# A change to a kernel

A Trainium2 kernel in Tile. Each change is traced through the code before it is run; then its result is given, and at the end why.

## The inputs

From the reference program:

~~~python
D_MODEL = 1024
BATCH = 1
SEQ = 512
DEPTH = 1
DEC_BATCH = 8
DEC_SEQ = 4
PAST_LEN = 512
PAGE_SIZE = 128
N_HEADS = 16
HEAD_DIM = D_MODEL // N_HEADS
N_KV_HEADS = 4
GROUP = N_HEADS // N_KV_HEADS
KV_WIDTH = N_KV_HEADS * HEAD_DIM
L_CMP = 32
L_SLC = 64
N_SEL = 16
WINDOW = 512
N_BRANCH = 3
CMP_HIDDEN = 2 * HEAD_DIM
C_CONV = D_MODEL // 2
CONV_W = 31
D_FFN = -(-(8 * D_MODEL) // (3 * 256)) * 256
Q_WIDTH = N_HEADS * HEAD_DIM
N_IN = Q_WIDTH + 6 * KV_WIDTH + N_HEADS * N_BRANCH + 2 * C_CONV + 2 * D_MODEL
SPLITS = (Q_WIDTH,
          Q_WIDTH + 6 * KV_WIDTH,
          Q_WIDTH + 6 * KV_WIDTH + N_HEADS * N_BRANCH,
          Q_WIDTH + 6 * KV_WIDTH + N_HEADS * N_BRANCH + 2 * C_CONV)
ATTN_SCALE = HEAD_DIM ** -0.5
SLC_Q_BLOCK = 64
WIN_Q_BLOCK = 128
EPS = 1e-6
FORCE_BONUS = 1e4
NEG_SCORE = -1e9
kernel_name = 'nsa_conformer_hybrid_step'
_drawn_inputs = setup_inputs
def setup_inputs(seed: int = 0) -> dict:
    key = jax.random.key(seed)
    ks = jax.random.split(key, 24)
    def nrm(k, shape, scale=1.0):
        return jax.random.normal(k, shape, jnp.float32) * scale
    n_pages = PAST_LEN // PAGE_SIZE
    n_used = DEC_BATCH * n_pages
    n_pool = n_used + (n_used + 3) // 4
    wb = min(WINDOW, PAST_LEN)
    page_table = jax.random.permutation(ks[5], n_pool)[:n_used].reshape(DEC_BATCH, n_pages).astype(jnp.int32)
    return {
        'x_prompt': nrm(ks[0], (BATCH, SEQ, D_MODEL)),
        'x_sample': nrm(ks[1], (DEC_BATCH, DEC_SEQ, D_MODEL)),
        'cache_kv': nrm(ks[2], (DEPTH, n_pool, PAGE_SIZE, 4, N_KV_HEADS, HEAD_DIM)),
        'state_win': nrm(ks[3], (DEPTH, DEC_BATCH, wb, 2, N_KV_HEADS, HEAD_DIM)),
        'state_conv': nrm(ks[4], (DEPTH, DEC_BATCH, CONV_W - 1, C_CONV), 0.5),
        'page_table': page_table,
        'c_prompt': nrm(ks[6], (BATCH, D_MODEL)),
        'c_sample': nrm(ks[7], (DEC_BATCH, D_MODEL)),
        'w_ada': nrm(ks[8], (DEPTH, D_MODEL, 6 * D_MODEL), 0.5 * D_MODEL ** -0.5),
        'b_ada': nrm(ks[9], (DEPTH, 6 * D_MODEL), 0.01),
        'norm_gain': 1.0 + nrm(ks[10], (DEPTH, 4, D_MODEL), 0.02),
        'w_in': nrm(ks[11], (DEPTH, D_MODEL, N_IN), D_MODEL ** -0.5),
        'w_cmp1': nrm(ks[12], (DEPTH, 2, L_CMP * HEAD_DIM, CMP_HIDDEN), (L_CMP * HEAD_DIM) ** -0.5),
        'b_cmp1': nrm(ks[13], (DEPTH, 2, CMP_HIDDEN), 0.01),
        'w_cmp2': nrm(ks[14], (DEPTH, 2, CMP_HIDDEN, HEAD_DIM), CMP_HIDDEN ** -0.5),
        'w_dw': nrm(ks[15], (DEPTH, CONV_W, C_CONV), CONV_W ** -0.5),
        'b_dw': nrm(ks[16], (DEPTH, C_CONV), 0.01),
        'ln_conv_g': 1.0 + nrm(ks[17], (DEPTH, C_CONV), 0.02),
        'ln_conv_b': nrm(ks[18], (DEPTH, C_CONV), 0.01),
        'w_pw2': nrm(ks[19], (DEPTH, C_CONV, D_MODEL), C_CONV ** -0.5),
        'w_out': nrm(ks[20], (DEPTH, D_MODEL, D_MODEL), D_MODEL ** -0.5),
        'w_ffn_in': nrm(ks[21], (DEPTH, D_MODEL, 2 * D_FFN), D_MODEL ** -0.5),
        'w_ffn_out': nrm(ks[22], (DEPTH, D_FFN, D_MODEL), D_FFN ** -0.5),
    }
def setup_inputs(seed=0):
    import zlib
    import numpy as np
    out = dict(_drawn_inputs(seed))
    spreads = {}
    factors = {'b_ada': 3.577,
     'norm_gain': 2.695,
     'b_cmp1': 8.0,
     'b_dw': 8.0,
     'ln_conv_g': 8.0,
     'ln_conv_b': 8.0}
    for name, (base, spread) in spreads.items():
        noise = np.random.default_rng([zlib.crc32(name.encode()), seed]).standard_normal(out[name].shape)
        drawn = base * np.exp(spread * noise) if base else spread * noise
        out[name] = jnp.asarray(drawn.astype(out[name].dtype))
    for name, factor in factors.items():
        out[name] = (out[name] * factor).astype(out[name].dtype)
    return out
~~~

## The kernel

This version passes the check below. Parts that the changes do not touch are left out, as marked.

~~~python
import heapq
import math
from collections import deque
from contextlib import ExitStack
import concourse.bass as bass
import concourse.tile as tile
from concourse import mybir
from concourse._compat import with_exitstack
import concourse._compat as _compat
def _warn_once_fixed(msg, *args, **kwargs):
    pass
_compat.warn_once_per_call_stack = _warn_once_fixed
_compat.log.warn_once_per_call_stack = _warn_once_fixed
try:
    import concourse.bass as _b
    _b.log.warn_once_per_call_stack = _warn_once_fixed
except Exception:
    pass
F32 = mybir.dt.float32
F32R = mybir.dt.float32r
I32 = mybir.dt.int32
AF = mybir.ActivationFunctionType
OP = mybir.AluOpType
AX = mybir.AxisListType
PSUM = bass.MemoryType.PSUM
T = 544
HT = 272
TP = 512
NS = 32
NEG = -1e30
EPS = 1e-6
C_ID, C_ONE, C_TRI, C_MC, C_MN, C_MW, C_PC, C_MT, C_MB, C_END = 0, 128, 256, 384, 448, 704, 708, 710, 714, 716
V_BADA, V_G, V_DW, V_BDW, V_LG, V_LB, V_B1, V_W2, V_END = 0, 48, 80, 204, 208, 212, 216, 218, 346
STREAM = [("ada", i, k) for i in range(3) for k in range(8)]
# ... lines 35 to 37 left out
FIRST = {}
for _n, _e in enumerate(STREAM):
    FIRST.setdefault(_e[0] + str(_e[1]), _n)
FO_K = ((0, 8), (8, 8), (16, 6))
NG = 3
TA = 234.464
GL = (75.197, 71.425, 76.887, 69.607)
def at(g, x):
    t = TA + 14 + sum(GL[:g])
    return t + x * GL[g] / 10 if x <= 10 else t + GL[g] + (x - 10) * 6.4
TO = at(3, 10.345)
NF = 12
KEEP = at(3, 12) + 0.1
KEPT = (5, 6, 7)
LN = 164
XT = 50
TS = TO + 48 + 6 * NF
SLOT = 1.51
TG = TS + SLOT * (7 * (22 - NF // 2) + 2)
def fo_entry(ft, kg):
    return (ft // 4 * 3 + kg) * 4 + ft % 4
# ... lines 59 to 82 left out
RING = _plan()
WHEN = {e[1:]: e[0] for e in RING}
KV_ORDER = [0, 1, 2, 4, 3, 5]
@with_exitstack
def body(ctx, tc, xT, cT, cst, sel, vecs, b1row, wall, w1, pool_rows, kwin, vwin, convst, ptab,
# ... lines 88 to 91 left out
    def ev(t, f, *a):
        count[0] += 1
        heapq.heappush(heap, (t, count[0], f, a))
    def spawn(t, gen):
        def step():
            try:
                n = next(gen)
            except StopIteration:
                return
            assert n >= t
            ev(n, step)
        ev(t, step)
    def run_until(t):
        while heap and heap[0][0] < t:
            _, _, f, a = heapq.heappop(heap)
            f(*a)
    def run():
        while heap:
            _, _, f, a = heapq.heappop(heap)
            f(*a)
    cons = ctx.enter_context(tc.tile_pool(name="cons", bufs=1))
    wp = ctx.enter_context(tc.tile_pool(name="wp", bufs=1))
    ps = ctx.enter_context(tc.tile_pool(name="ps", bufs=1, space=PSUM))
    def P_mm():
        return ps.tile([128, 512], F32, name="mm", tag="mm", bufs=2)
    def P_big():
        return ps.tile([128, 2, 512], F32, name="big", tag="big", bufs=2)
    def P_sc():
        return P_big()[:, 0]
    def P_pt():
        return ps.tile([128, 512], F32, name="pt", tag="pt", bufs=1)
    def P_pv():
        return ps.tile([128, 512], F32, name="pv", tag="pv", bufs=1)
    def mm(out, lhsT, rhs, start, stop, **more):
        pe.matmul(out, lhsT, rhs, start=start, stop=stop, **more)
    def hi(dst, src, scale=1.0):
        act.activation(dst, src, AF.Copy, scale=scale)
    def lo(dst, src, h, eng=None):
        (eng or dve).tensor_sub(dst, src, h.bitcast(F32))
    mid = ExitStack()
    m2p = mid.enter_context(tc.tile_pool(name="m2p", bufs=1, side="right"))
    ho = ExitStack()
    hp = ho.enter_context(tc.tile_pool(name="hp", bufs=1, side="right"))
    cs_raw = hp.tile([128, 8, 9], F32, name="cs_raw")
    nc.sync.dma_start(cs_raw, cT.rearrange("p (k b) -> p k b", k=8))
    c = cons.tile([128, C_END], F32, name="c")
    vc = cons.tile([128, V_END], F32, name="vc")
    ident = c[:, C_ID:C_ID + 128]
    ones = c[:, C_ONE:C_ONE + 128]
    epst = cons.tile([128, 3], F32, name="epst")
    dve.memset(epst[:, 0:1], EPS * 1024)
    dve.memset(epst[:, 1:2], EPS * 512)
    NB = 3
    def is_raw(j):
        _, kind, n = RING[j]
        return kind in ("ada", "qs", "sf") or kind == "glu" and n < NG
# ... lines 148 to 164 left out
    def load_more(end=len(RING)):
        while rst["load"] < end:
            j = rst["load"]
            _, kind, n = RING[j]
            own = kind == "ada" and 15 < n < 32 and n % 2
            pl, tag, bufs = (xr, "xraw", 1) if own else (wp, "wraw", NB)
            if j < 4 + NG and j % 3:
                pl, tag, bufs = late_pools["araw"], "araw", 5
            if kind == "sf" and (n - NF) % 4 == 3:
                pl, tag, bufs = late_pools["sraw"], "sraw", 1
            if out[tag] == bufs:
                break
            out[tag] += 1
            rst["load"] = j + 1
            src, k = entry(j)
            raw = pl.tile([128, 1024], F32, name=tag, tag=tag, bufs=bufs)
            if j == 6 + NG:
                load_w1()
            nc.sync.dma_start(raw[:, :k], src)
            raws[j] = raw, k, tag
    def raw_done(*tags):
        for tag in tags:
            out[tag] -= 1
        load_more()
    def split_upto(i):
        while rst["split"] <= min(i, len(RING) - 1):
# ... lines 191 to 197 left out
            h, l = ((kp if own else wp).tile([128, 1024], F32R, name=w, tag=w, bufs=3 if own else 2) for w in ("wh", "wl"))
# ... lines 199 to 204 left out
    def take(kind, n):
        i = rst["use"]
        rst["use"] = i + 1
        assert RING[i][1:] == (kind, n), (RING[i], kind, n)
        if is_raw(i):
            return raws.pop(i)[::2]
        split_upto(i)
        j = i + 1
        while j < len(RING) and is_raw(j):
            j += 1
        if j - i <= NB - 1:
            split_upto(j)
        load_more()
        return splits.pop(i)
    def when(kind, n):
        return WHEN[kind, n]
    def zmm(psl, w, rh, rl, k0, nk, sl, start, stop):
        h, l = w
        for k in range(nk):
            mm(psl, h[:, k, :], rh[:, k0 + k, sl], start and k == 0, False)
            mm(psl, h[:, k, :], rl[:, k0 + k, sl], False, False)
        for k in range(nk):
            mm(psl, l[:, k, :], rh[:, k0 + k, sl], False, stop and k == nk - 1)
    def zhalf(kind, w, hf, rh, rl, nk, evac):
        p = P_mm()
        zmm(p[:, :HT], w, rh, rl, 0, nk, slice(hf * HT, hf * HT + HT), True, True)
        evac(p[:, :HT], hf)
    def ztile(kind, n, rh, rl, nk, evac):
        t = when(kind, n)
        def first():
            w = take(kind, n)
            zhalf(kind, w, 0, rh, rl, nk, evac)
            ev(t + 0.358 * nk, zhalf, kind, w, 1, rh, rl, nk, evac)
        ev(t, first)
    cs = hp.tile([128, 8, 32], F32, name="cs")
    dve.memset(cs, 0.0)
    adaT = cons.tile([128, 6, 8, 9], F32, name="adaT")
    ada_ps = {}
    selq = cons.tile([128, 32], F32, name="selq")
    seqs = selq[:, 0:9]
    def ada_product(p, k, raw):
        for q in range(4):
            mm(p[32 * q:32 * q + 32, 0:256], cs[:, k], raw[:, q * 256:q * 256 + 256], k == 0, k == 7)
    def ada_quarters(p):
        z = hp.tile([128, 256], F32, name="adaz", tag="adaz", bufs=2)
        act.activation(z, p[:, 0:256], AF.Copy)
        return z
    def ada_turned(z):
        p = P_pt()
        for a in range(2):
            ins = pe.transpose(p[:, a * 128:a * 128 + 128], z[:, a * 128:a * 128 + 128], ident).ins
        return ins, p[:, 0:256].rearrange("p (a q s) -> p a q s", a=2, q=4)[:, :, :, 0:9]
    def ada_bias(part):
        return vc[:, V_BADA + 8 * part:V_BADA + 8 * part + 8].rearrange("p (q a) -> p a q", a=2)
    def ada_first(qt, p, z):
        ins = pe.transpose(p[:, 128:256], z, ident).ins
        t = p[:, 128:256].rearrange("p (part a s) -> p part a s", part=2, a=2)[:, :, :, 0:9]
        bias = vc[:, V_BADA:V_BADA + 16].rearrange("p (part k) -> p part k", part=2)[:, :, 2 * qt:2 * qt + 2, None]
        dve.tensor_add(adaT[:, 0:2, 2 * qt:2 * qt + 2], t, bias.to_broadcast([128, 2, 2, 9]))
        return ins
    def ada_part(part, bank):
        def step(k):
            raw, tag = take("ada", 8 * part + k)
            if k == 0:
                ada_ps[part] = bank()
            ada_product(ada_ps[part], k, raw)
            raw_done(tag)
            split_upto(rst["use"])
            if k == 7:
                z = ada_quarters(ada_ps.pop(part))
                ev(when("ada", 8 * part + 7) + 4.968, turn, z)
        def turn(z):
            dve.tensor_add(adaT[:, part].rearrange("p (q a) b -> p a q b", a=2), ada_turned(z)[1],
                           ada_bias(part)[:, :, :, None].to_broadcast([128, 2, 4, 9]))
        for k in range(8):
            ev(when("ada", 8 * part + k), step, k)
    gains = vc[:, V_G:V_G + 32].rearrange("p (n k) -> p n k", n=4)
    def modulation(dst, part, gi, plus1):
        gb = gains[:, gi, :, None].to_broadcast([128, 8, 9])
        if plus1:
            dve.scalar_tensor_tensor(dst, adaT[:, part], 1.0, gb, op0=OP.add, op1=OP.mult)
        else:
            dve.tensor_mul(dst, adaT[:, part], gb)
    hS = hp.tile([128, 8, NS], F32, name="hS")
    hh = hp.tile([128, 8, T], F32R, name="hh", tag="hh")
    hl = hp.tile([128, 8, T], F32R, name="hl", tag="hl")
    RC = (0, 96, 176)
    def rstd_from(accs, dst, n_feat, tiles):
        nh = len(tiles)
        p = tiles[0]()
        for m, a in enumerate(accs):
            for j in range(3 * nh):
                o = j // 3 * HT + RC[j % 3]
                mm(p[0:96, j:j + 1], a[:, o:o + 96], ones[:, 0:1], m == 0 and j == 0,
                   m == len(accs) - 1 and j == 3 * nh - 1)
        r = cons.tile([96, 6], F32, name="rsT", tag="rsT", bufs=2)[:, :3 * nh]
        act.activation(r, p[0:96, 0:3 * nh], AF.Sqrt, bias=epst[0:96, 0:1] if n_feat == 1024 else epst[0:96, 1:2])
        dve.reciprocal(r, r)
        for h in range(nh):
            p = tiles[h]()
            for j, o in enumerate(RC):
                mm(p[:, o:o + 96], r[:, 3 * h + j:3 * h + j + 1].to_broadcast([96, 128]), ident[0:96, 0:96], True, True)
            if dst is None:
                return p[:, :HT]
            d = dst[h]
            act.activation(d, p[:, :HT], AF.Copy) if h == 0 else dve.tensor_copy(d, p[:, :HT])
    def norm_rows(pl, k, hf, x, rs, A, S, dst_h, dst_l, keep=None):
        n = HT if hf == 0 else HT - NS
        sl = slice(hf * HT, hf * HT + HT)
        xk, rk = x[:, sl], rs if keep is None else rs[:, sl]
        xn = pl.tile([128, HT], F32, name="xn", tag="xn", bufs=3)
        s = S[:, k, 0:1]
        dve.scalar_tensor_tensor(xn[:, :n], xk[:, :n], A[:, k, 0:1], rk[:, :n], op0=OP.mult, op1=OP.mult)
        h, l = dst_h[:, k, sl], dst_l[:, k, sl]
        act.activation(h[:, :n], xn[:, :n], AF.Identity, bias=s)
        dve.scalar_tensor_tensor(l[:, :n], xn[:, :n], s, h[:, :n].bitcast(F32), op0=OP.add, op1=OP.subtract)
    def norm_samples(pl, k0, x, rs, A, S, dst_h, dst_l, v=None):
        k1 = k0 + 4
        v = pl.tile([128, 4, NS], F32, name="xs", tag="xn", bufs=3) if v is None else v
        v4 = v.rearrange("p k (b t) -> p k b t", t=4)
        dve.tensor_mul(v, x[:, k0:k1, TP:], rs[:, None].to_broadcast([128, 4, NS]))
        dve.tensor_mul(v4, v4, A[:, k0:k1, 1:9, None].to_broadcast([128, 4, 8, 4]))
        dve.tensor_add(v4, v4, S[:, k0:k1, 1:9, None].to_broadcast([128, 4, 8, 4]))
        hi(dst_h[:, k0:k1, TP:], v)
        lo(dst_l[:, k0:k1, TP:], v, dst_h[:, k0:k1, TP:])
    A0 = cons.tile([128, 8, 9], F32, name="A0")
    idx = hp.tile([128, 32], I32, name="idx")
    pti = hp.tile([128, 32], I32, name="pti")
    ptf = hp.tile([128, 32], F32, name="ptf")
# ... lines 334 to 336 left out
    NPG = pages_.shape[0]
    SPE = mybir.EngineType.SP
    def gather(X, bq, pages=range(8)):
        for pg in pages:
            col = bq * 8 + pg
            page = nc.values_load(pti[0:1, col:col + 1], engines=[SPE], min_val=0, max_val=NPG - 1,
                                  skip_runtime_bounds_check_because="a page table holds pages of the pool")
            ins = nc.sync.dma_start(X[:, pg], pages_[bass.ds(page, 1), :, 0:512].rearrange("n r e -> (n r) e"))
        return ins.ins
    cx = ExitStack()
    xp = cx.enter_context(tc.tile_pool(name="xp", bufs=1))
    w1t, Xs, gelu = [], [], {}
    w2 = vc[:, V_W2:V_W2 + 128].rearrange("p (k d) -> p k d", k=2)
    def load_w1():
        for kd in range(2):
            t_ = xp.tile([128, 2048], F32, name="w1t", tag="w1t%d" % kd)
            nc.sync.dma_start(t_, w1[:, kd])
            w1t.append(t_.rearrange("p (l m) -> p l m", m=128))
    def load_pages(bq, pages=range(8)):
        if pages[0] == 0:
            Xs.append((m2p, xp)[bq % 2].tile([128, 8, 512], F32, name="X", tag=("m2", "X1")[bq % 2]))
        return gather(Xs[bq], bq, pages)
    h1k = xp.tile([128, 4, 8, 16], F32, name="h1k")
    h1v = xp.tile([128, 4, 2, 4, 32], F32, name="h1v")
# ... lines 361 to 374 left out
    with tc.tile_pool(name="p0", bufs=1) as p0:
        late_pools["araw"] = p0
        x0 = p0.tile([128, 8, T], F32, name="x0")
# ... lines 378 to 382 left out
        first = [xp.tile([128, 4, 1024], F32, name="first", tag="X1"), m2p.tile([128, 4, 1024], F32, name="first", tag="m2")]
        first = [first[n // 4][:, n % 4] for n in range(8)]
        load_more(1)
        for n in range(8):
            if n == 4:
                load_more(NG)
            if n == 2:
                nc.sync.dma_start(vc, vecs)
            nc.sync.dma_start(first[n], wall[n // 2][:, (n % 2) * 1024:(n % 2) * 1024 + 1024])
        load_more()
        nc.sync.dma_start(c[:, C_TRI:], cst[:, C_TRI:])
        act.activation(cs[:, :, 0:9], cs_raw, AF.Silu)
        act.activation(epst[:, 2:3], cs[:, 0, 0:1], AF.Sqrt, bias=epst[:, 0:1], scale=0.0)
        pool.memset(h1v, 0.0)
        acc = p0.tile([128, T], F32, name="acc")
        READY = (0, 1, 3)
        wt = hl[:, 7, 0:128].bitcast(F32)
        dve.memset(wt, 1.0)
        pw = P_big()[:, 0]
        def warm(n, src, dst=pw):
            for _ in range(n):
                mm(dst[:, 0:src.shape[1]], wt, src, True, True)
        warm(18, wt)
        for k in range(8):
            sq = acc if k == 0 else p0.tile([128, T], F32, name="sq", tag="sq", bufs=2)
# ... lines 408 to 412 left out
        lng = cons.tile([128, 4], F32, name="lng")
        dve.tensor_add(selq, ident[:, 0:32], ident[:, 32:64])
        for q in (64, 96):
            dve.tensor_add(selq, selq, ident[:, q:q + 32])
        w0s = []
        def gated(f):
            h = p0.tile([128, 8, 128], F32R, name="w0h", tag="w0h", bufs=NG)
            l = p0.tile([128, 8, 128], F32R, name="w0l", tag="w0l", bufs=NG)
            w0s.append((h, l))
            raw, tag = take("glu", f)
            raw = raw.rearrange("p (k m) -> p k m", k=8)
            hi(h, raw)
            lo(l, raw, h)
            raw_done(tag)
        gated(0)
        second = xp.tile([128, 4, 1024], F32, name="second", tag="X1")
        cond, zs = {}, {}
        def cond_tile(qt, j):
            if j == 0:
                cond[qt] = (P_pt, P_pv)[qt % 2]()
            n = 4 * qt + j
            raw, tag = (first[n], None) if qt < 2 else take("ada", n) if qt == 2 else (second[:, j], None)
            for i in range(2):
                for q in range(4):
                    o = 512 * i + 128 * q
                    ins = pe.matmul(cond[qt][32 * q:32 * q + 32, 0:128], cs[:, 2 * j + i], raw[:, o:o + 128],
                                    start=j == 0 and i == 0, stop=j == 3 and i == 1).ins
            if qt == 0 and j < 3:
                warm(2, raw[:, 0:128])
            if tag:
                raw_done(tag)
            if qt == 0 and j == 3:
                for m in range(4):
                    nc.sync.dma_start(second[:, m], wall[6 + m // 2][:, (m % 2) * 1024:(m % 2) * 1024 + 1024])
            if qt == 3 and j == 0:
                load_pages(0)
            if qt == 3 and j == 3:
                load_pages(1)
            return ins
        def cond_copy(qt):
            z = hp.tile([128, 128], F32, name="adaz", tag="adaz", bufs=2)
            act.activation(z, cond[qt][:, 0:128], AF.Copy)
            return z
        def cond_end(qt, z):
            ins = ada_first(qt, cond[qt], z)
            if qt == 0:
                warm(5, z)
            r = slice(2 * qt, 2 * qt + 2)
            dve.scalar_tensor_tensor(A0[:, r], adaT[:, 1, r], 1.0, gains[:, 0, r, None].to_broadcast([128, 2, 9]),
                                     op0=OP.add, op1=OP.mult)
            return ins
        last = sq
        rs = p0.tile([128, T], F32, name="rs", tag="sq", bufs=2)
# ... lines 466 to 468 left out
        for k in range(2):
            done = dve.tensor_mul(x0[:, k], x0[:, k], rs).ins
        with tc.issue_after(done):
            dve.tensor_scalar(lng, vc[:, V_LG:V_LG + 4], math.sqrt(512.0), None, op0=OP.mult)
            dve.tensor_copy(ptf, pti)
# ... lines 474 to 476 left out
        z = cond_copy(0)
        gated(1)
        cond_end(0, z)
        b0, b1_ = P_big(), P_big()
        gl = [[P_mm(), P_mm()], [b0[:, 0], b0[:, 1]], [b1_[:, 0], b1_[:, 1]]]
        def rows(k):
            a, sh = A0[:, k, 0:1], adaT[:, 0, k, 0:1]
            xt = p0.tile([128, TP], F32, name="xt", tag="xt", bufs=2)
            dve.tensor_scalar(xt, x0[:, k, 0:TP], a, sh, op0=OP.mult, op1=OP.add)
            for sl in (slice(0, HT), slice(HT, TP)):
                act.activation(hh[:, k, sl], x0[:, k, sl], AF.Identity, bias=sh, scale=a)
                ins = dve.tensor_sub(hl[:, k, sl], xt[:, sl], hh[:, k, sl].bitcast(F32)).ins
            return ins
        def samples(k):
            r = slice(k, k + 2)
            v = hS[:, r]
            v4 = v.rearrange("p k (b t) -> p k b t", t=4)
            dve.tensor_mul(v4, x0[:, r, TP:].rearrange("p k (b t) -> p k b t", t=4),
                           A0[:, r, 1:9, None].to_broadcast([128, 2, 8, 4]))
            dve.tensor_add(v4, v4, adaT[:, 0, r, 1:9, None].to_broadcast([128, 2, 8, 4]))
            hi(hh[:, r, TP:], v)
            lo(hl[:, r, TP:], v, hh[:, r, TP:])
        def opened(k, parts=range(3)):
            order = [(part, f) for part in parts for f in range(NG)]
            if k == 0:
                order = [(part, f) for f in range(NG) for part in (0, 2, 1)]
            for part, f in order:
                for hf in range(2):
                    sl = slice(hf * HT, hf * HT + HT)
                    w, r = w0s[f][part == 1], (hl if part == 2 else hh)
                    ins = pe.matmul(gl[f][hf][:, :HT], w[:, k], r[:, k, sl], start=k == 0 and part == 0,
                                    stop=k == 7 and part == 2).ins
            return ins
        for k in range(8):
            done = rows(k)
            if k == 0:
                gated(2)
            if k < 6:
                with tc.issue_after(done):
                    dve.tensor_mul(x0[:, k + 2], x0[:, k + 2], rs)
            if k % 2 == 0:
                samples(k)
            if k < 6 and k % 2:
                for j in range(4):
                    last = cond_tile(k // 2 + 1, j)
                z = cond_copy(k // 2 + 1)
                with tc.issue_after(last):
                    last = opened(k, (0,))
                with tc.issue_after(last):
                    last = cond_end(k // 2 + 1, z)
                with tc.issue_after(last):
                    opened(k, (1, 2))
            else:
                opened(k)
        split_upto(rst["use"])
    QB = hp.tile([128, 512], F32, name="QB", tag="QB").rearrange("p (r b h j t) -> p r b h j t", r=2, b=8, h=2, j=4)
    pool.memset(QB, 0.0)
    gaS = hp.tile([128, 8, NS], F32, name="gaS")
    KCS = hp.tile([128, 2, 8, 16], F32, name="KCS")
    VCS = hp.tile([128, 512], F32, name="VCS", tag="VCS").rearrange("p (a e) -> p a e", a=2)
    zo = ExitStack()
    zp = zo.enter_context(tc.tile_pool(name="zp", bufs=1, side="right"))
    K = zp.tile([128, 2, 2, T], F32, name="K")
    V = zp.tile([128, 4, 2, 256], F32, name="V")
    Vn = zp.tile([128, 2, 256], F32, name="Vn")
    pool.memset(Vn, 0.0)
    gates = zp.tile([128, 4, 48], F32, name="gates")
    gA = zp.tile([128, 8], F32, name="gA")
    gC = zp.tile([128, 4], F32, name="gC")
    KCB = zp.tile([128, 2, 4, 160], F32R, name="KCB")
    VC = zp.tile([128, 4, 64], F32, name="VC")
    P1 = ExitStack()
    cp = P1.enter_context(tc.tile_pool(name="cp", bufs=1))
    xr = cp
    hist = cp.tile([128, 4, 30 + TP], F32, name="hist", tag="hist")
    hst = cp.tile([128, 4, 8, 34], F32, name="hst")
    cy = cp.tile([128, 4, T], F32, name="cy")
    dve.memset(hist[:, :, 0:30], 0.0)
    for ct in range(4):
        nc.gpsimd.dma_start(hst[:, ct, :, 0:30], convst[:, ct])
    def half_sigmoid(dst, src):
        act.activation(dst, src, AF.Tanh, scale=0.5)
    def glu(ct):
        at_ = cp.tile([128, T], F32, name="at", tag="at", bufs=2)
        def ev_a(p, hf):
            act.activation(at_[:, hf * HT:hf * HT + HT], p, AF.Copy, scale=0.5)
        def ev_b(p, hf):
            sg = cp.tile([128, HT], F32, name="sg", tag="sg", bufs=2)
            half_sigmoid(sg, p)
            a = at_[:, hf * HT:hf * HT + HT]
            if hf == 0:
                dve.scalar_tensor_tensor(hist[:, ct, 30:30 + HT], sg, 1.0, a, op0=OP.add, op1=OP.mult)
            else:
                n = HT - NS
                dve.scalar_tensor_tensor(hist[:, ct, 30 + HT:], sg[:, :n], 1.0, a[:, :n], op0=OP.add, op1=OP.mult)
                dve.scalar_tensor_tensor(hst[:, ct, :, 30:34], sg[:, n:].rearrange("p (b t) -> p b t", t=4), 1.0,
                                         a[:, n:].rearrange("p (b t) -> p b t", t=4), op0=OP.add, op1=OP.mult)
        for n, e in ((2 * ct, ev_a), (2 * ct + 1, ev_b)):
            if n < NG:
                for hf in range(2):
                    e(gl[n][hf][:, :HT], hf)
            else:
                ztile("glu", n, hh, hl, 8, e)
    dw = vc[:, V_DW:V_DW + 124].rearrange("p (c k) -> p c k", c=4)
    def conv(ct, t, step):
        y = cy[:, ct, :TP]
        ys = cy[:, ct, TP:].rearrange("p (b t) -> p b t", t=4)
        b = vc[:, V_BDW + ct:V_BDW + ct + 1]
        hs0 = hst[:, ct, :, 0:4]
        win = bass.AP(tensor=hs0.tensor, offset=hs0.offset, ap=[hs0.ap[0], [34, 8], [1, 4], [1, 31]])
        pr_ = cp.tile([128, 8, 4, 31], F32, name="cpr", tag="cpr", bufs=1)
        pool.tensor_mul(pr_, win, dw[:, ct, None, None, :].to_broadcast([128, 8, 4, 31]))
        dve.tensor_reduce(ys, pr_, axis=AX.X, op=OP.add)
        dve.tensor_scalar(ys, ys, b, None, op0=OP.add)
        for k in range(31):
            yield t + step * k
            w = dw[:, ct, k:k + 1]
            if k == 0:
                dve.tensor_scalar(y, hist[:, ct, 0:TP], w, b, op0=OP.mult, op1=OP.add)
            else:
                dve.scalar_tensor_tensor(y, hist[:, ct, k:k + TP], w, y, op0=OP.mult, op1=OP.add)
    def layer_norm(t):
# ... lines 599 to 601 left out
        acc = cp.tile([128, T], F32, name="lacc", tag="cpr", bufs=1)
        rs = [cp.tile([128, HT], F32, name="lrs", tag="sg", bufs=2) for hf in range(2)]
# ... lines 604 to 606 left out
        for hf in range(2):
            sl = slice(hf * HT, hf * HT + HT)
            p = P_pt()
            mm(p[:, :HT], ones, acc[:, sl], True, True)
            act.activation(rs[hf], p[:, :HT], AF.Copy, scale=1.0 / 512)
        yield t + 5.524
        for ct in range(4):
# ... lines 614 to 618 left out
            else:
                sq = cp.tile([128, T], F32, name="lsq", tag="at", bufs=2)
# ... lines 621 to 625 left out
        cyh = cp.tile([128, 4, T], F32R, name="cyh", tag="hist")
        cyl = xp.tile([128, 4, T], F32R, name="cyl", tag="w1t0")
        cyhl.extend((cyh, cyl))
        for ct in range(4):
# ... lines 630 to 633 left out
            hi(cyh[:, ct], cy[:, ct])
            lo(cyl[:, ct], cy[:, ct], cyh[:, ct])
    def compress_sample(pl, t, step):
        for bq in range(2, 4):
# ... lines 638 to 654 left out
    def kv_tile(n, kd, pr):
        t = when("kv", n)
        if kd in (2, 4):
            r = kd // 2 - 1
            def ev_k(p, hf):
                act.activation(K[:, r, pr, hf * HT:hf * HT + HT], p, AF.Copy)
            ztile("kv", n, hh, hl, 8, ev_k)
            ev(t + 9.66, lambda: nc.scalar.dma_start(o_kv[:, 2 * kd + pr], K[:, r, pr]))
            return
        def alloc():
            zts[kd, pr] = cp.tile([128, T], F32, name="zt", tag="zt", bufs=4)
        def ev_z(p, hf):
            act.activation(zts[kd, pr][:, hf * HT:hf * HT + HT], p, AF.Copy)
        ev(t, alloc)
        ztile("kv", n, hh, hl, 8, ev_z)
        def rest():
            z = zts[kd, pr]
            nc.scalar.dma_start(o_kv[:, 2 * kd + pr], z)
            if kd in (3, 5):
                r = (kd - 3) // 2
                p = P_sc()
                for kt in range(4):
                    pe.transpose(p[:, kt * 128:kt * 128 + 128], z[:, kt * 128:kt * 128 + 128], ident)
                act.activation(V[:, :, r, pr * 128:pr * 128 + 128], p.rearrange("p (k e) -> p k e", k=4), AF.Copy)
                p2 = P_sc()
                pe.transpose(p2[0:32, 0:128], z[:, TP:], ident)
                act.activation(Vn[0:32, r, pr * 128:pr * 128 + 128], p2[0:32, 0:128], AF.Copy)
        ev(t + 10.799, rest)
    def compress_prompt(t):
        yield t - 11.816
        Xc = xp.tile([128, 2, 4, 256], F32, name="Xc", tag="X1")
        b1 = cp.tile([1, 256], F32, name="b1")
# ... lines 687 to 704 left out
        h1 = cp.tile([128, 128], F32, name="h1")
# ... lines 706 to 709 left out
        h1T = cp.tile([128, 2, 4, 16], F32, name="h1T")
        dve.tensor_copy(h1T.rearrange("p a g b -> p (a g b)"), p[:, 0:128])
        h1r = cp.tile([128, 4, 8, 16], F32, name="h1r", tag="at", bufs=2)
# ... lines 713 to 717 left out
        kcb = cp.tile([128, 4, 160], F32, name="kcb", tag="cpr", bufs=1)
# ... lines 719 to 728 left out
    def gate_tile():
        t = when("g", 0)
        selt = cp.tile([48, 2, 128], F32, name="selt")
        nc.gpsimd.dma_start(selt.rearrange("p s r -> p (s r)"), sel)
        zg = cp.tile([48, T], F32, name="zg", tag="at", bufs=2)
        def ev_g(p, hf):
            act.activation(zg[:, hf * HT:hf * HT + HT], p[0:48], AF.Copy)
# ... lines 736 to 748 left out
        gm = cp.tile([128, 2, 8, 4], F32, name="gm")
# ... lines 750 to 752 left out
        gC2 = cp.tile([128, 8], F32, name="gC2")
# ... lines 754 to 759 left out
    def q_sample(f):
        g, jj = divmod(f, 2)
        h2, pr = g % 2, g // 2
        raw, tag = take("qs", f)
        raw = raw.rearrange("p (k m) -> p k m", m=128)
# ... lines 765 to 770 left out
        z = hp.tile([128, 128], F32, name="qz", tag="adaz", bufs=2)
        act.activation(z, p[:, 0:128], AF.Copy)
        def rest():
            p = P_pt()
            mm(p[:, 0:32], z, selq, True, True)
            for jp in range(2):
                src = p[64 * jp:64 * jp + 64, 0:32].rearrange("p (b t) -> p b t", t=4)
                act.activation(QB[64 * h2:64 * h2 + 64, pr, :, h2, 2 * jj + jp, :], src, AF.Copy, scale=0.125)
        ev(when("qs", f) + 1.919, rest)
    QS, KHL = {}, {}
    def q_tile(f):
        w = take("q", f)
        p = P_mm()
        zmm(p, w, hh, hl, 0, 8, slice(0, TP), True, True)
        QS[f] = ap_.tile([128, 2, TP], F32R, name="QS", tag="QS", bufs=3)
        hi(QS[f][:, 0], p, scale=0.125)
        dve.scalar_tensor_tensor(QS[f][:, 1], p, 0.125, QS[f][:, 0].bitcast(F32), op0=OP.mult, op1=OP.subtract)
    def pw2_tile(ft):
        def ev_p(p, hf):
            act.activation(m2h[0][:, ft, hf * HT:hf * HT + HT], p, AF.Copy, scale=0.5)
        t = when("pw2", ft)
        def first():
            w = take("pw2", ft)
            zhalf("pw2", w, 0, cyhl[0], cyhl[1], 4, ev_p)
            ev(t + -2.062, zhalf, "pw2", w, 1, cyhl[0], cyhl[1], 4, ev_p)
        ev(t, first)
    for ct in range(4):
        glu(ct)
    for ct in range(4):
# ... lines 800 to 814 left out
    def half_big():
        if not ada_b2:
            ada_b2.append(P_big())
            return ada_b2[0][:, 0]
        return ada_b2[0][:, 1]
    for part in (2, 3):
# ... lines 821 to 825 left out
    def alloc_m2():
        m2h.append(m2p.tile([128, 8, T], F32, name="m2", tag="m2"))
# ... lines 828 to 837 left out
    ap_ = P2.enter_context(tc.tile_pool(name="ap", bufs=1))
    sp = P2.enter_context(tc.tile_pool(name="sp", bufs=1))
    NBK = 10
    PB = ap_.tile([128, NBK, 512], F32, name="PB")
    oS = sp.tile([128, 8, NS], F32, name="oS")
    O, SNT = {}, {}
    hmask = ap_.tile([128, 4], F32, name="hmask")
    pool.memset(hmask, 0.0)
    SN2 = [ap_.tile([128, 5, 4, 16], F32, name="sn%d" % n) for n in range(2)]
# ... lines 847 to 849 left out
    def gb_tile(f):
        def ev_gb(p, hf):
            sg = ap_.tile([128, 2, 136], F32, name="sg", tag="sg", bufs=2).rearrange("p a n -> p (a n)")
            half_sigmoid(sg, p)
            d = m2[:, f, hf * HT:hf * HT + HT]
            dve.scalar_tensor_tensor(d, sg, 1.0, d, op0=OP.add, op1=OP.mult)
        ztile("gb", f, hh, hl, 8, ev_gb)
    def ga_tile(f):
        g, jj = divmod(f, 2)
        def ev_ga(p, hf):
            n = HT if hf == 0 else HT - NS
            sg = ap_.tile([128, 2, 136], F32, name="sg", tag="sg", bufs=2).rearrange("p a n -> p (a n)")
            half_sigmoid(sg, p)
            if hf == 1:
                pool.tensor_scalar(gaS[:, f], sg[:, n:], 1.0, None, op0=OP.add)
            o = O[g][:, jj, hf * HT:hf * HT + n]
            dve.scalar_tensor_tensor(o, sg[:, :n], 1.0, o, op0=OP.add, op1=OP.mult)
            d = m2[:, f, hf * HT:hf * HT + n]
            pool.tensor_add(d, d, o)
        def ev_last(p, hf):
            n = HT if hf == 0 else HT - NS
            half_sigmoid(sgl()[:, jj, hf * HT:hf * HT + n], p[:, :n])
            if hf == 1:
                act.activation(gaS[:, f], p[:, n:], AF.Tanh, scale=0.5)
                pool.tensor_scalar(gaS[:, f], gaS[:, f], 1.0, None, op0=OP.add)
        ztile("ga", f, hh, hl, 8, ev_ga if g < 3 else ev_last)
    sgls = []
    def sgl():
        if not sgls:
            sgls.append(ap_.tile([128, 2, TP], F32, name="sgl", tag="QS", bufs=3))
        return sgls[0]
    def compressed(g, t):
# ... lines 882 to 887 left out
        sT = ap_.tile([128, TP], F32, name="sT", tag="PC", bufs=1)
# ... lines 889 to 897 left out
        m_ = ap_.tile([128, 4, 4], F32, name="m_", tag="m_", bufs=2)
# ... lines 899 to 909 left out
    def split_keys(g):
        h2, pr = g % 2, g // 2
        src = K[64 * h2:64 * h2 + 64, :, pr, 0:TP]
        kh = ap_.tile([128, 2, TP], F32R, name="KH", tag="KH", bufs=1)
        kl = ap_.tile([128, 2, TP], F32R, name="KL", tag="KL", bufs=1)
        for a in (h2, 1 - h2):
            hi(kh[64 * a:64 * a + 64], src)
        for a in range(2):
            lo(kl[64 * a:64 * a + 64], src, kh[64 * h2:64 * h2 + 64])
        KHL[g] = kh, kl
    BLOCKS = ((4, 5), (6, 8), (0, 3), (6, 0))
    def unit(g, i, t, dq, dp):
# ... lines 922 to 924 left out
        mx = ap_.tile([128, 2, 2, 4], F32, name="mx", tag="mx", bufs=3)
        P = [PB[:, a:a + i + 1] for a in BLOCKS[i]]
# ... lines 927 to 956 left out
        def values(lhsT, pts, start, stop):
            m = pts.rearrange("p (a b n) -> p b a n", a=2, b=2)
            for jp in range(2):
                mm(pv[64 * jp:64 * jp + 64, 0:256].rearrange("p (a n) -> p a n", a=2), lhsT, m[:, jp], start, stop)
        steps = [(r, kt) for r in range(2) for kt in range(i + 1)]
        nb = (i + 2) // 2
        for b in range(nb):
            yield t + dq + (b + 0.141) * dp / nb
            bursts = []
            for m in range(2 * b, min(2 * b + 2, i + 1)):
                two = steps[2 * m:2 * m + 2]
                p = P_big()
                s = ap_.tile([128, 2, TP], F32, name="pT", tag="pT", bufs=2)
# ... lines 970 to 975 left out
            if b == nb - 1:
                p = P_pt()
                pe.transpose(p[:, 0:128], SNT[g][:, i:i + 2].rearrange("p a j b -> p (a j b)"), ident)
                PC = ap_.tile([128, 4, 128], F32, name="PC", tag="PC", bufs=1)
# ... lines 980 to 986 left out
        if g == 3:
            blk = slice(i * 128, i * 128 + 128)
            o = ap_.tile([128, 2, 136], F32, name="sg", tag="sg", bufs=2)[:, :, 0:128]
# ... lines 990 to 993 left out
        if i == 0:
            O[g] = ap_.tile([128, 2, TP], F32, name="O", tag="O", bufs=2)
        act.activation(O[g][:, :, i * 128:i * 128 + 128], pv[:, 0:256].rearrange("p (a n) -> p a n", a=2), AF.Copy)
    def attn(g):
        ev(at(g, 0.173) + -0.36, split_keys, g)
        spawn(at(g, 0.082), compressed(g, at(g, 0.15)))
        def units():
            for i in range(4):
                t, e, v = (at(g, x) for x in ((0, 1), (1, 3), (3, 6), (6, 10))[i] + (((1, 3, 6, 10)[i] + 2),))
                t += 0.02
                spawn(t, unit(g, i, t, e - t, v - e))
        ev(at(g, 0) + 5.914, units)
    def sample_attn(t0, step):
        pr_ = sp.tile([128, 640], F32, name="spr")
# ... lines 1008 to 1010 left out
        def load(b):
            ks = sp.tile([128, 4, 512], F32, name="ks", tag="ks", bufs=1)
            for pg in range(4):
                pool.indirect_dma_start(out=ks[:, pg], out_offset=None, in_=rows2,
                                        in_offset=bass.IndirectOffsetOnAxis(ap=idx[:, 4 * b + pg:4 * b + pg + 1],
                                                                            axis=0))
            kw = sp.tile([128, 2, 512], F32, name="kw", tag="kw", bufs=1)
            act.dma_start(kw, kwin[b])
            act.dma_start(o_wk[b], kw)
            tl[b] = ks, kw
        load(0)
        KN = sp.tile([128, 4, 128], F32, name="KN", tag="os_", bufs=1)[:, 0].rearrange("p (a r n) -> p a r n", a=2, r=2)
# ... lines 1023 to 1030 left out
        s = sp.tile([128, 4, 16], F32, name="cs_")
        pcp = sp.tile([128, 4, 32], F32, name="pcp", tag="sPN", bufs=1)
        m_ = sp.tile([128, 4], F32, name="cm_")
# ... lines 1034 to 1045 left out
        PCT = sp.tile([128, 4, 128], F32, name="PCT")
# ... lines 1047 to 1058 left out
        SN = sp.tile([128, 8, 32], F32, name="SN")
        dve.tensor_add(SN.rearrange("p b n -> p (b n)"), p[:, 0:256], c[:, C_MN:C_MN + 256])
        snm = sp.tile([128, 8], F32, name="snm")
# ... lines 1062 to 1064 left out
        for b in range(8):
# ... lines 1066 to 1077 left out
            vw = sp.tile([128, 4, 256], F32, name="vw", tag="kw", bufs=1)
# ... lines 1079 to 1081 left out
            mx = sp.tile([128, 4], F32, name="smx", tag="smx", bufs=2)
# ... lines 1083 to 1094 left out
            PT = sp.tile([128, 512], F32, name="sPT", tag="sPT", bufs=1)
            act.activation(PT, p[:, 0], AF.Copy)
            PN = sp.tile([128, 128], F32, name="sPN", tag="sPN", bufs=1)
# ... lines 1098 to 1112 left out
            if bh == 0:
                os_ = sp.tile([128, 4, 128], F32, name="os_", tag="os_", bufs=1)
# ... lines 1115 to 1117 left out
            if bh == 3:
# ... lines 1119 to 1122 left out
                ot = sp.tile([128, 4, 128], F32, name="ot", tag="sPT", bufs=1)
# ... lines 1124 to 1134 left out
    for part in (4, 5):
# ... lines 1136 to 1143 left out
    def sample_merge():
        pool.tensor_mul(oS, oS, gaS)
        pool.tensor_add(m2[:, :, TP:], m2[:, :, TP:], oS)
    ev(at(3, 6.215), sample_merge)
    M = []
    def split_rows(k0, k1, hf):
        if not M:
            M.extend((hp.tile([128, 8, T], F32R, name="mh", tag="hh"), hp.tile([128, 8, T], F32R, name="ml", tag="hl")))
        sl = slice(hf * HT, hf * HT + HT)
        hi(M[0][:, k0:k1, sl], m2[:, k0:k1, sl])
        lo(M[1][:, k0:k1, sl], m2[:, k0:k1, sl], M[0][:, k0:k1, sl])
# ... lines 1155 to 1159 left out
    NP = (HT, HT - NS)
# ... lines 1161 to 1177 left out
    def out_tile(hf, ft, first, last):
        if hf == 0:
            w = take("out0", ft)
            if ft in KEPT:
                kept[ft] = w
        else:
            w = kept[ft] if ft in KEPT else take("out1", ft)
        zhalf("out", w, hf, M[0], M[1], 8, lambda p, hf: y_evac(p[:, :HT], hf, ft, G1, first, last))
    def first_rows():
        yst[0] = (m2[:, :, 0:HT], [hp.tile([128, 512], F32, name="ya0", tag="QB")[:, :HT]],
                  lambda: hp.tile([128, 512], F32, name="ysq0", tag="VCS")[:, :HT])
# ... lines 1189 to 1194 left out
    yp = ctx.enter_context(tc.tile_pool(name="yp", bufs=1))
    x1 = yp.tile([128, 8, T], F32, name="x1", tag="x1")
    dp = ctx.enter_context(tc.tile_pool(name="dp", bufs=1, space=bass.MemoryType.DRAM))
    xd = dp.tile([128, 8, T], F32, name="xd")
    def load_x(k):
        nc.sync.dma_start(x1[:, k:k + 2], xT.rearrange("p (k t) -> p k t", k=8)[:, k:k + 2])
    for k in range(0, 8, 2):
        ev(TO + 5.248 + 1.92 * k, load_x, k)
    A2 = yp.tile([128, 8, 9], F32, name="A2")
    G3 = yp.tile([128, 8, 9], F32, name="G3")
# ... lines 1205 to 1207 left out
    h2p = ctx.enter_context(tc.tile_pool(name="h2p", bufs=1))
    h2h = h2p.tile([128, 8, T], F32R, name="h2h", tag="h2h")
    h2l = h2p.tile([128, 8, T], F32R, name="h2l", tag="h2l")
    def ysq():
        return yp.tile([128, HT], F32, name="ysq", tag="ysq", bufs=2)
    def add_rows(y, x, rs, k, n):
        dve.tensor_mul(y[:, k:k + n], y[:, k:k + n], rs[:, None].to_broadcast([128, n, HT]))
        dve.tensor_add(x[:, k:k + n], x[:, k:k + n], y[:, k:k + n])
    def second_norm(hf, t, step):
# ... lines 1217 to 1220 left out
        acc2 = yp.tile([128, HT], F32, name="ya2", tag="ya2", bufs=2)
# ... lines 1222 to 1237 left out
    def last_norm(hf, t, step):
        y, accs, _ = yst[hf]
        xh = x2[:, :, hf * HT:hf * HT + HT]
        yield t
        rs = rstd_from(accs, None, 1024, (P_pt,))
        for k in range(0, 8, 2):
            yield t + 4.446 + k * step
            add_rows(y, xh, rs, k, 2)
            for m in (k, k + 1):
                (nc.sync if m % 2 or hf == 0 else act).dma_start(o_y[:, m, hf * HT:hf * HT + HT], xh[:, m])
    def half_tile(kind, n, hf, rh, rl, evac):
        def step():
            zhalf(kind, take(kind, n), hf, rh, rl, 8, evac)
        ev(when(kind, n), step)
    ko = ExitStack()
    kp = ko.enter_context(tc.tile_pool(name="kp", bufs=1, side="right"))
    for n, (k0, k1) in enumerate(((0, 2), (2, 4), (4, 6), (6, 8))):
        ev(KEEP + 0.02 * n, split_rows, k0, k1, 1)
    def second_rows():
        yst[1] = (m2[:, :, HT:], [yp.tile([128, HT], F32, name="ya1")], ysq)
# ... lines 1258 to 1265 left out
    ua = ctx.enter_context(tc.tile_pool(name="ua", bufs=1))
    uh[0] = ua.tile([128, 22, HT], F32R, name="uh0")
    ul[0] = ua.tile([128, 22, HT], F32R, name="ul0")
    fp = ctx.enter_context(tc.tile_pool(name="fp", bufs=1))
    late_pools["sraw"] = fp
    if True:
        sas = {}
        def ev_a(p, hf, f):
            sas[f, hf] = yp.tile([128, HT], F32, name="sa", tag="sa", bufs=2)
            act.activation(sas[f, hf], p, AF.Silu)
        def ev_b(p, hf, f):
            sl = slice(hf * HT, hf * HT + HT)
            sa = sas.pop((f, hf))
            dve.tensor_mul(sa, sa, p)
            hi(uh[hf][:, f], sa)
            lo(ul[hf][:, f], sa, uh[hf][:, f])
        def fi(n):
            return lambda p, hf: (ev_a, ev_b)[n % 2](p, hf, n // 2)
# ... lines 1284 to 1287 left out
    up = ctx.enter_context(tc.tile_pool(name="up", bufs=1, side="right"))
    uh[1] = up.tile([128, 22, HT], F32R, name="uh1")
    ul[1] = up.tile([128, 22, HT], F32R, name="ul1")
# ... lines 1291 to 1299 left out
    def small(tag, bufs):
        return yp.tile([128, HT], F32, name=tag, tag=tag, bufs=bufs)
    def sums(t, step):
        yield t
        sf = yp.tile([128, 16, HT], F32R, name="sf", tag="x1")
        forms["S1"], forms["S2"] = (sf[:, 0:4], sf[:, 4:8]), (sf[:, 8:12], sf[:, 12:16])
        st = fp.tile([128, 4, HT], F32, name="st")
        def put(name, v, k):
            h, l = forms[name]
            hi(h[:, k:k + 2], v)
            lo(l[:, k:k + 2], v, h[:, k:k + 2])
        def less(a, k, v):
            dve.tensor_sub(v, a[0][:, k:k + 2].bitcast(F32), v)
            dve.tensor_add(v, v, a[1][:, k:k + 2].bitcast(F32))
        def difference(v, a, b, rows):
            dve.tensor_sub(v, a[0][:, rows].bitcast(F32), b[0][:, rows].bitcast(F32))
            dve.tensor_add(v, v, a[1][:, rows].bitcast(F32))
            dve.tensor_sub(v, v, b[1][:, rows].bitcast(F32))
# ... lines 1318 to 1333 left out
        forms["S4"] = fp.tile([128, 4, HT], F32R, name="s4h"), fp.tile([128, 4, HT], F32R, name="s4l")
        for k in (0, 2):
            put("S4", st[:, k:k + 2], k)
    def last_sum():
        for k, v in enumerate(s3):
            hi(S3[0][:, k], v)
            lo(S3[1][:, k], v, S3[0][:, k])
# ... lines 1341 to 1344 left out
    order = []
# ... lines 1346 to 1348 left out
    raw, split, bank, keep = {}, {}, {}, {}
    one, two = slice(0, 512), slice(512, 1024)
    def form(i):
# ... lines 1352 to 1365 left out
        w = wp.tile([128, 1024], F32R, name=("wh", "wl")[i % 2], tag=("wh", "wl")[i % 2], bufs=2)
# ... lines 1367 to 1378 left out
        if m == "M3":
            raw_done(raw[f][3])
    def gated(v, s, hf, f):
        dve.tensor_mul(v, v, s)
        hi(uh[hf][:, f], v)
        lo(ul[hf][:, f], v, uh[hf][:, f])
    def seed(b, f, src, scale):
        bank[b, f] = {"Q": P_pv, "N": P_pt, "R": P_sc}[b]()[:, :HT]
        act.activation(bank[b, f], src, AF.Copy, scale=scale)
# ... lines 1388 to 1436 left out
    y2 = h2p.tile([128, 2, 8, HT], F32, name="y2", tag="h2h")
    x2 = h2p.tile([128, 8, T], F32, name="x2", tag="h2l")
    nc.gpsimd.dma_start(x2, xd)
    for hf in range(2):
        yst[hf] = y2[:, hf], [yp.tile([128, HT], F32, name="ya2", tag="ya2", bufs=2)], ysq
    def fo_tile(hf, ft):
        p = P_mm()
        for kg, (k0, nk) in enumerate(FO_K):
            w = take("fo%d" % hf, fo_entry(ft, kg))
            zmm(p[:, :HT], w, uh[hf], ul[hf], k0, nk, slice(0, HT), kg == 0, kg == 2)
        y_evac(p[:, :HT], hf, ft, G3, ft == 0, ft == 7)
    for hf in range(2):
# ... lines 1449 to 1487 left out
    def cols(v, n):
        return np.asarray(v).reshape(n, 128).T
# ... lines 1490 to 1498 left out
    def ftiles(w, k=8):
        w = np.asarray(w)
        n = w.shape[1] // 128
        return w.reshape(k, 128, n, 128).transpose(2, 1, 0, 3)
    def chunks(ft, per):
        n, p, k, m = ft.shape
        out = ft.reshape(n // per, per, p, k * m).transpose(0, 2, 1, 3).reshape(n // per, p, per * k * m)
        if out.shape[2] < 2048:
            out = np.concatenate([out, np.zeros((n // per, p, 2048 - out.shape[2]), f)], 2)
        return out
    def pairs(a, b):
        return np.stack([a, b], 1).reshape(-1, *a.shape[1:])
# ... lines 1511 to 1561 left out
_OUTS = [("y", (128, 8, T)), ("kv", (128, 12, T)), ("conv", (128, 4, 30)), ("convs", (128, 4, 8, 34)),
# ... lines 1563 to 1578 left out
def kernel(**inputs):
# ... lines 1580 to 1586 left out
    for name, a in _layouts({k: _np.asarray(v) for k, v in inputs.items()}).items():
        a = _np.ascontiguousarray(a)
        arrays[f"in_{name}_dram"] = a
        args.append(nc.dram_tensor(f"in_{name}_dram", a.shape, _mybir.dt.from_np(a.dtype), kind="ExternalInput").ap())
    for name, shape in _OUTS:
        args.append(nc.dram_tensor(f"out_{name}_dram", shape, F32, kind="ExternalOutput").ap())
# ... lines 1593 to 1597 left out
~~~

## The check

Each version is built for the chip and then run in the instruction-level simulator with its race detector on. The run must end, and the outputs must be finite and agree with the reference within bounds. A version can fail by a data race, a semaphore race, a deadlock, NaN or inf, wrong values, a read of memory that it has not written, or a refusal by the build. The simulator fills memory that was never written with NaN and refuses most reads of bytes that still belong to an earlier tile. Tile gives a tile its slot at its first write; tiles of one tag take their slots in the order in which the code first writes them, while other ready work may be reordered; a deadlock over slots is found when the kernel is built.

## Change 1, to the kernel above

~~~diff
--- before.py
+++ after.py
@@ -382,10 +382,8 @@
             nc.sync.dma_start(x0[:, k], xv[:, k])
         first = [xp.tile([128, 4, 1024], F32, name="first", tag="X1"), m2p.tile([128, 4, 1024], F32, name="first", tag="m2")]
         first = [first[n // 4][:, n % 4] for n in range(8)]
-        load_more(1)
+        load_more(NG)
         for n in range(8):
-            if n == 4:
-                load_more(NG)
             if n == 2:
                 nc.sync.dma_start(vc, vecs)
             nc.sync.dma_start(first[n], wall[n // 2][:, (n % 2) * 1024:(n % 2) * 1024 + 1024])
@@ -415,7 +413,7 @@
         for q in (64, 96):
             dve.tensor_add(selq, selq, ident[:, q:q + 32])
         w0s = []
-        def gated(f):
+        for f in range(NG):
             h = p0.tile([128, 8, 128], F32R, name="w0h", tag="w0h", bufs=NG)
             l = p0.tile([128, 8, 128], F32R, name="w0l", tag="w0l", bufs=NG)
             w0s.append((h, l))
@@ -424,7 +422,6 @@
             hi(h, raw)
             lo(l, raw, h)
             raw_done(tag)
-        gated(0)
         second = xp.tile([128, 4, 1024], F32, name="second", tag="X1")
         cond, zs = {}, {}
         def cond_tile(qt, j):
@@ -474,9 +471,7 @@
             dve.tensor_scalar(idx, ptf, 256.0, c[:, C_PC + 1:C_PC + 2], op0=OP.mult, op1=OP.add)
         for j in range(4):
             cond_tile(0, j)
-        z = cond_copy(0)
-        gated(1)
-        cond_end(0, z)
+        cond_end(0, cond_copy(0))
         b0, b1_ = P_big(), P_big()
         gl = [[P_mm(), P_mm()], [b0[:, 0], b0[:, 1]], [b1_[:, 0], b1_[:, 1]]]
         def rows(k):
@@ -497,20 +492,16 @@
             hi(hh[:, r, TP:], v)
             lo(hl[:, r, TP:], v, hh[:, r, TP:])
         def opened(k, parts=range(3)):
-            order = [(part, f) for part in parts for f in range(NG)]
-            if k == 0:
-                order = [(part, f) for f in range(NG) for part in (0, 2, 1)]
-            for part, f in order:
-                for hf in range(2):
-                    sl = slice(hf * HT, hf * HT + HT)
-                    w, r = w0s[f][part == 1], (hl if part == 2 else hh)
-                    ins = pe.matmul(gl[f][hf][:, :HT], w[:, k], r[:, k, sl], start=k == 0 and part == 0,
-                                    stop=k == 7 and part == 2).ins
+            for part in parts:
+                for f in range(NG):
+                    for hf in range(2):
+                        sl = slice(hf * HT, hf * HT + HT)
+                        w, r = w0s[f][part == 1], (hl if part == 2 else hh)
+                        ins = pe.matmul(gl[f][hf][:, :HT], w[:, k], r[:, k, sl], start=k == 0 and part == 0,
+                                        stop=k == 7 and part == 2).ins
             return ins
         for k in range(8):
             done = rows(k)
-            if k == 0:
-                gated(2)
             if k < 6:
                 with tc.issue_after(done):
                     dve.tensor_mul(x0[:, k + 2], x0[:, k + 2], rs)
@@ -585,7 +576,7 @@
         hs0 = hst[:, ct, :, 0:4]
         win = bass.AP(tensor=hs0.tensor, offset=hs0.offset, ap=[hs0.ap[0], [34, 8], [1, 4], [1, 31]])
         pr_ = cp.tile([128, 8, 4, 31], F32, name="cpr", tag="cpr", bufs=1)
-        pool.tensor_mul(pr_, win, dw[:, ct, None, None, :].to_broadcast([128, 8, 4, 31]))
+        dve.tensor_mul(pr_, win, dw[:, ct, None, None, :].to_broadcast([128, 8, 4, 31]))
         dve.tensor_reduce(ys, pr_, axis=AX.X, op=OP.add)
         dve.tensor_scalar(ys, ys, b, None, op0=OP.add)
         for k in range(31):
~~~

### Trace

1. The diff, hunk by hunk.
 - a. `load_more(1)` becomes `load_more(NG)` and the `if n == 4: load_more(NG)` is removed. This touches the order of DMAs on the SP queue and the tags wraw and araw.
 - b. `def gated(f)` becomes `for f in range(NG)`, and `gated(0)` is removed. This touches w0h and w0l (3 buffers each) and the `take`/`raw_done` counters. The names `f`, `h`, `l`, `raw` and `tag` become locals of `body`.
 - c. `z = cond_copy(0)`, `gated(1)`, `cond_end(0, z)` becomes `cond_end(0, cond_copy(0))`. This touches tag adaz.
 - d. `opened` loses its special order for k == 0. This touches the six PSUM banks of `gl` and their start/stop flags. `gated(2)` is removed from the k loop.
 - e. `pool.tensor_mul(pr_, win, ...)` in `conv` becomes `dve.tensor_mul`. This touches hst, vc and cpr.

2. Hunk a, run by hand.
 - With NG = 3, the araw condition is `j < 4 + NG and j % 3`. So j = 0 goes to wraw and j = 1, 2 go to araw.
 - `late_pools["araw"] = p0` is set at the top of the `with` block, before `load_more`.
 - The `load_more(NG)` call stops at j = 3, with out = {wraw 1, araw 2}.
 - The eight `first` DMAs follow, into X1 and m2, with vecs at n == 2. They share no slot with wraw or araw.
 - The later bare `load_more()` loads j = 3 (wraw), 4 and 5 (araw) and 6 (wraw). At j = 7 the tag is wraw with out == 3 == NB, so it breaks.
 - The old code reached the same state at that line. Only the DMA issue order differs, and no DMA among them reads what another wrote.
 - Does any consumer rely on that order? The Trainium skill's DMA page ("Two DMAs through the same engine are not ordered") gives none, so here each consumer relies on a wait for its DMA's completion. Tile emits those waits per tile, so the reordering closes.

3. Hunk b, the ring cursor.
 - `take` asserts `RING[i][1:] == (kind, n)`. The old sequence of takes was glu 0, glu 1, glu 2, then ada 8.. in `cond_tile` at qt == 2.
 - Between the old calls, `cond_tile(0, j)` runs with qt < 2 and uses `first[n]`, with no take. `cond_tile(1, j)` likewise takes nothing.
 - The new sequence is therefore glu 0, 1, 2, ada 8, which is identical. The assertion holds, and `is_raw` gives true for glu with n < 3.
 - `raw_done` by hand: f = 0 frees wraw (3 to 2), and `load_more` loads j = 7 (back to 3) and breaks at j = 8. f = 1 and 2 free araw (4 to 3 to 2), and each `load_more` breaks at j = 8 on wraw.
 - The break comes before the `if j == 6 + NG: load_w1()` test could see j = 9, so w1's load stays where it was, behind later frees.

4. Hunk b, slots and waits.
 - The DMA of j = 7 needs the wraw slot of glu 0. Its readers are `hi(h, raw)` on ScalarE and `lo(l, raw, h)` on VectorE, both traced before `raw_done(tag)`.
 - Could a wait close a cycle? The reads of glu 1 and 2 wait on DMAs j = 1 and 2, issued into fresh slots that wait for nothing. w0h and w0l have 3 buffers and take 3 tiles, all first writes. No wait points forward in the code.
 - The splits now stand ahead of the rs work on ACT and DVE. That can delay the engines but depends on nothing behind them. No deadlock arises.

5. Hunk b, names that become locals of `body`.
 - Does an inner function now see a different value? `cond_tile` assigns its own `raw, tag`. `load_more` assigns `raw`, and `zmm` assigns `h, l`. `norm_rows` assigns `h, l`. `ga_tile`, `q_tile` and the later `gated(v, s, hf, f)` take or set theirs.
 - `form` reads `raw` from `body`, which is rebound by `raw, split, bank, keep = {}, {}, {}, {}` before the final phase.
 - The removed `gated` has three former calls, and all three are gone. The later `def gated` is another function, defined in the final phase.
 - `last = sq` refers to `sq`, which the loop over f does not assign.

6. Hunk c.
 - Argument evaluation runs `cond_copy(0)` first, so adaz is written from `cond[0]` before `ada_first` transposes it. `cond[0]` was accumulated by `cond_tile(0, 0..3)` above.
 - `warm(5, z)` still writes `pw` before `b1_` takes that slot. The P_big order (pw, b0, b1_) is unchanged among the printed lines.

7. Hunk d, accumulation.
 - Each `gl[f][hf]` is its own bank: two mm tiles, and the halves of two big tiles of [128, 2, 512] fp32, each half 2048 bytes.
 - At k = 0 the new order is part 0 for every f and hf, then part 1, then part 2. For each bank the first matmul is part 0 with `start=k == 0 and part == 0` true, and it occurs once.
 - Middle trip k = 3: `opened(3, (0,))` then `opened(3, (1, 2))`, start false in both. Last trip k = 7: (0,) then (1, 2) or the full call; the stop falls on part 2, the last write to each bank.
 - Do interleaved groups clear one another's has_written bits? The Trainium skill's PSUM page says a `first_mm` clears the whole 2 KiB bank on the quadrants written. There is one group per bank, so nothing is lost.

8. Hunk d, operands.
 - At k = 0, `opened` reads w0s[0..2], all filled earlier now. It reads hh[:, 0] and hl[:, 0] over 0:544. `rows(0)` writes 0:272 and 272:512; `samples(0)` writes 512:544 for k = 0 and 1 before `opened(0)`.
 - The trip k = 1 finds its sample columns from `samples(0)`. No unwritten bytes are read. Only the order of fp32 additions changes at k = 0, a rounding-size effect.

9. Hunk e, legality.
 - `win` is [p], [34, 8], [1, 4], [1, 31]: three free dims, furthest element 7·34 + 3 + 30 = 271, the last of the 8·34 = 272 in that ct row. The broadcast dw operand has steps 0, 0, 1, and pr_ is 8·4·31. The skill's layout `s3s3d3_tt` names three 3-D patterns, which fits.
 - Both inputs are fp32 SBUF from partition 0, so the cross-quadrant hang condition of the VectorE page does not arise.
 - An overlapping read is harmless because the output is a separate tile.

10. Hunk e, ordering.
 - hst is written by the gpsimd DMA (0:30) and by `ev_b` on VectorE (30:34). The product now reads it on VectorE, then `tensor_reduce` reads pr_ on VectorE.
 - The VectorE page warns that a same-engine read after write needs a semaphore. Both are ordinary tile accesses outside any critical section, so Tile's tracking supplies the wait.
 - cpr has one buffer. A new pr_ waits on the previous tile's readers, traced earlier, and VectorE's next instruction was already waiting on the product, so no new cycle forms.
 - The remaining lines of `conv` are printed. Lines 800 to 814, which spawn it, are left out and unchanged.

11. Weighing.
 - The change returns the splits to one early block, restores a plain matmul order and moves one product to VectorE.
 - The riskiest new access is the hand-built overlapping `win` on VectorE. It is closed by its extent of 271 inside 272 and by three free dims.
 - Next is the ring order, closed by the take sequence in step 3. No fault was found, so the forecast is a pass.

Verdict before the run: it passes the check (chance of passing: 95 in 100).

### Result

The version passed the check.

## Why change 1 passed

A near version read memory that it had not written, or went out of bounds:

~~~text
RuntimeError: Attempt to read data for sbuf tensor w0l_300 (id: 52) accessed memory that's uninitialized
~~~

From that version to this one (the hunks that bear on the fault; 2 others are left out):

~~~diff
--- before.py
+++ after.py
@@ -416,5 +414,5 @@
             dve.tensor_add(selq, selq, ident[:, q:q + 32])
         w0s = []
-        def gated(f):
+        for f in range(NG):
             h = p0.tile([128, 8, 128], F32R, name="w0h", tag="w0h", bufs=NG)
             l = p0.tile([128, 8, 128], F32R, name="w0l", tag="w0l", bufs=NG)
@@ -423,9 +421,6 @@
             raw = raw.rearrange("p (k m) -> p k m", k=8)
             hi(h, raw)
-            def rest():
-                lo(l, raw, h)
-                raw_done(tag)
-            return rest
-        gated(0)()
+            lo(l, raw, h)
+            raw_done(tag)
         second = xp.tile([128, 4, 1024], F32, name="second", tag="X1")
         cond, zs = {}, {}
@@ -477,7 +472,5 @@
         for j in range(4):
             cond_tile(0, j)
-        z = cond_copy(0)
-        low = [gated(1)]
-        cond_end(0, z)
+        cond_end(0, cond_copy(0))
         b0, b1_ = P_big(), P_big()
         gl = [[P_mm(), P_mm()], [b0[:, 0], b0[:, 1]], [b1_[:, 0], b1_[:, 1]]]
@@ -500,22 +493,14 @@
             lo(hl[:, r, TP:], v, hh[:, r, TP:])
         def opened(k, parts=range(3)):
-            order = [(part, f, hf) for part in parts for f in range(NG) for hf in range(2)]
-            if k == 0:
-                order = [(part, f, hf) for part in (0, 2) for hf in range(2) for f in range(2)]
-                order += [(1, f, hf) for f in range(2) for hf in range(2)]
-                order += [(part, 2, hf) for part in (0, 2, 1) for hf in range(2)]
-            for part, f, hf in order:
-                sl = slice(hf * HT, hf * HT + HT)
-                w, r = w0s[f][part == 1], (hl if part == 2 else hh)
-                ins = pe.matmul(gl[f][hf][:, :HT], w[:, k], r[:, k, sl], start=k == 0 and part == 0,
-                                stop=k == 7 and part == 2).ins
+            for part in parts:
+                for f in range(NG):
+                    for hf in range(2):
+                        sl = slice(hf * HT, hf * HT + HT)
+                        w, r = w0s[f][part == 1], (hl if part == 2 else hh)
+                        ins = pe.matmul(gl[f][hf][:, :HT], w[:, k], r[:, k, sl], start=k == 0 and part == 0,
+                                        stop=k == 7 and part == 2).ins
             return ins
         for k in range(8):
             done = rows(k)
-            if k == 0:
-                low.append(gated(2))
-            if k < 2:
-                with tc.issue_after(done):
-                    low[k]()
             if k < 6:
                 with tc.issue_after(done):
~~~

The place most easily broken is the first `opened(0)`. It reads `w0s[f][part == 1]` for every f from 0 to 2, so all three `w0l` tiles must be written before it in program order. Here `for f in range(NG)` runs `hi(h, raw)` and `lo(l, raw, h)` for f = 0, 1, 2 before the k loop starts, so each matmul follows its writer and Tile orders the pair.

The near version returned `lo` as `rest`. It ran `gated(0)()` at once, kept `low = [gated(1)]` and appended `gated(2)` at k = 0. The loop then ran `low[k]()`: `low[0]` (tile 1) at k = 0, and `low[1]` (tile 2) only at k = 1. Yet `opened(0)` already contained `(part, 2, hf) for part in (0, 2, 1)`, whose part 1 reads the low tile of f = 2. That read came one trip before its write. The message names only `w0l_300`; that it is the f = 2 tile follows from the code.

The deciding rule comes from the code and the message: a read traced ahead of its tile's first write gets no dependency on that write. The passing kernel before the change was protected because its `gated(2)` did both `hi` and `lo` before `opened(0)`.

The product moved to `dve` stays inside its tile: 7·34 + 3 + 30 = 271, the last index of 272.

On a chip. No chip run of this version is shown, and a pass in the simulator leaves that open.

The trace in hindsight. The forecast was right. Step 8 decided it, with "w0s[0..2], all filled earlier now"; steps 3 and 4 support it through the take order and the three buffers. Step 7 is false in "Last trip k = 7: (0,) then (1, 2) or the full call": k = 7 fails `k < 6`, so only the full `opened(k)` runs. Steps 2 and 3 rest on the left-out `_plan` where they give wraw as the tag of j = 7 and 8, since the `own` test needs the kind and number of those entries. The result settles that the build finds no slot deadlock from the earlier loads and splits, and, for the simulator, that the overlapping `win` is accepted on VectorE.

To carry over. When the writes that fill a set of tiles are moved or deferred around a loop, list which tiles the first trip reads and check that each one's write is traced before that trip's first read.
